# A change to a kernel

A Trainium2 kernel in raw Bass. Each change is traced through the code before it is run; then its result is given, and at the end why.

## The inputs

From the reference program:

~~~python
D_MODEL = 2048
BATCH = 1
SEQ = 512
DEPTH = 1
CHUNK = 64
HEAD_DIM = 64
SWA_Q_HEADS = D_MODEL // 128
SWA_KV_HEADS = SWA_Q_HEADS // 4
SWA_WINDOW = 128
SWA_WINDOW_CHUNKS = SWA_WINDOW // CHUNK
SB_HEADS = D_MODEL // 128
SB_BLOCK = 128
N_MEM = 256
X_HEADS = 4
X_HEAD_DIM = 128
FFN_HIDDEN = -(-8 * D_MODEL // 768) * 256
ROPE_THETA = 10000.0
NORM_EPS = 1e-6
NEG_INF = -1e30
SWA_Q_W = SWA_Q_HEADS * HEAD_DIM
SWA_KV_W = SWA_KV_HEADS * HEAD_DIM
SB_W = SB_HEADS * HEAD_DIM
IN_SPLITS = (SWA_Q_W, SWA_Q_W + SWA_KV_W, SWA_Q_W + 2 * SWA_KV_W,
             SWA_Q_W + 2 * SWA_KV_W + SB_W, SWA_Q_W + 2 * SWA_KV_W + 2 * SB_W)
IN_WIDTH = SWA_Q_W + 2 * SWA_KV_W + 3 * SB_W
kernel_name = "hybrid_swa_sink_stickbreaking_gated_block"
_drawn_inputs = setup_inputs
def setup_inputs(seed: int = 0) -> dict:
    key = jax.random.key(seed)
    ks = jax.random.split(key, 24)
    f32 = jnp.float32
    def w(k, shape, fan_in):
        return jax.random.normal(k, shape, f32) * (fan_in ** -0.5)
    def gain(k, shape):
        return 1.0 + 0.02 * jax.random.normal(k, shape, f32)
    x = jax.random.normal(ks[0], (BATCH, SEQ, D_MODEL), f32)
    mem = jax.random.normal(ks[1], (BATCH, N_MEM, D_MODEL), f32)
    offset = jax.random.randint(ks[2], (BATCH, 1), 0, 4096, dtype=jnp.int32)
    positions = (jnp.arange(SEQ, dtype=jnp.int32)[None, :] + offset).astype(jnp.int32)
    return {
        "x": x,
        "mem": mem,
        "positions": positions,
        "norm_mix_g": gain(ks[3], (DEPTH, D_MODEL)),
        "w_in": w(ks[4], (DEPTH, D_MODEL, IN_WIDTH), D_MODEL),
        "sinks": 0.5 * jax.random.normal(ks[5], (DEPTH, SWA_Q_HEADS), f32),
        "w_branch_a": w(ks[6], (DEPTH, SWA_Q_W, D_MODEL), SWA_Q_W),
        "w_branch_b": w(ks[7], (DEPTH, SB_W, D_MODEL), SB_W),
        "w_gate": w(ks[8], (DEPTH, D_MODEL, 2 * D_MODEL), D_MODEL),
        "b_gate": 0.02 * jax.random.normal(ks[9], (DEPTH, 2 * D_MODEL), f32),
        "w_out": w(ks[10], (DEPTH, D_MODEL, D_MODEL), D_MODEL),
        "norm_cross_g": gain(ks[11], (DEPTH, D_MODEL)),
        "norm_mem_g": gain(ks[12], (DEPTH, D_MODEL)),
        "w_xq": w(ks[13], (DEPTH, D_MODEL, X_HEADS * X_HEAD_DIM), D_MODEL),
        "w_xkv": w(ks[14], (DEPTH, D_MODEL, 2 * X_HEADS * X_HEAD_DIM), D_MODEL),
        "w_xo": w(ks[15], (DEPTH, X_HEADS * X_HEAD_DIM, D_MODEL), X_HEADS * X_HEAD_DIM),
        "norm_ffn_g": gain(ks[16], (DEPTH, D_MODEL)),
        "w_gu": w(ks[17], (DEPTH, D_MODEL, 2 * FFN_HIDDEN), D_MODEL),
        "w_down": w(ks[18], (DEPTH, FFN_HIDDEN, D_MODEL), FFN_HIDDEN),
        "final_norm_g": gain(ks[19], (D_MODEL,)),
    }
def setup_inputs(seed=0):
    import zlib
    import numpy as np
    out = dict(_drawn_inputs(seed))
    spreads = {}
    factors = {'norm_mix_g': 6.066,
     'sinks': 8.0,
     'b_gate': 8.0,
     'norm_cross_g': 8.0,
     'norm_mem_g': 8.0,
     'norm_ffn_g': 4.146,
     'final_norm_g': 2.915}
    for name, (base, spread) in spreads.items():
        noise = np.random.default_rng([zlib.crc32(name.encode()), seed]).standard_normal(out[name].shape)
        drawn = base * np.exp(spread * noise) if base else spread * noise
        out[name] = __import__('jax').numpy.asarray(drawn.astype(out[name].dtype))
    for name, factor in factors.items():
        out[name] = (out[name] * factor).astype(out[name].dtype)
    return out
~~~

## The kernel

This version passes the check below. Parts that the changes do not touch are left out, as marked.

~~~python
import numpy as np
from contextlib import ExitStack, contextmanager
import concourse.bass as bass
from concourse import mybir
P = 128
D = 2048
S = 512
KT = D // P
HD = 64
HALF = HD // 2
SWA_HEADS, SWA_KV = D // 128, D // 128 // 4
SWA_W, KV_W = SWA_HEADS * HD, SWA_KV * HD
SB_W = (D // 128) * HD
PAIRS = SB_W // P
MIX_KT = SB_W // P
NM = 256
XH, XD = 4, 128
FFN = -(-8 * D // 768) * 256
UK = 8
RING = 4
AHEAD = RING - 1
GROUP = 4
GROUPS = FFN // P // GROUP
CHUNK = 64
EPS = 1e-6
NEG = -1e30
ROPE_THETA = 10000.0
QT = S // P
U_SB = 0
U_DB = U_SB + PAIRS * 6
# ... lines 31 to 39 stand in the diff
A_DB = PAIRS * 4
# ... lines 41 to 49 stand in the diff
B_GATE = 5 * KT
SINK = B_GATE + 2 * KT
PARAMS = SINK + SWA_HEADS
SB_OFF = (0, 512, 1024, 896)
SB_LEN = tuple(S - P * j for j in range(QT))
SB_COLS = sum(SB_LEN)
ROUND = float(3 << 22)
# ... lines 57 to 60 left out
class Tally:
    def __init__(self, n=0):
        self.n, self.loops = n, []
    def at(self, k=0):
        v = self.n + k
        for i, stride in self.loops:
            v = i * stride + v
        return v
    def add(self, k=1):
        self.n += k
@contextmanager
def repeat(eng, times, strides):
    with eng.Fori(0, times) as i:
        began = [(t, t.n, s) for t, s in strides]
        for t, s in strides:
            t.loops.append((i, s))
        yield i
        for t, n, s in began:
            assert t.n - n == s, (t.n - n, s)
            t.n = n + s * times
            t.loops.pop()
def block_kernel(nc, w, xT, memT, params, rope_const, pos, out):
# ... lines 83 to 85 left out
    with ctx:
        def sb(name, shape, dt, stack=ctx):
            return stack.enter_context(nc.sbuf_tensor(name, shape, dt))
        def sem(name):
            return ctx.enter_context(nc.semaphore(name))
        stat_x = sb("stat_x", [P, 3, 4], F32)
        par = sb("par", [P, PARAMS], F32)
        rc = sb("rc", [P, 2], F32)
        ident = sb("ident", [P, P], F32)
        ones = sb("ones", [P, P], F32)
# ... lines 96 to 98 left out
        rstd = sb("rstd", [P, S], F32)
        sq_sum = sb("sq_sum", [P, S], F32)
        act_hi = sb("act_hi", [P, KT, S], F32R)
        act_lo = sb("act_lo", [P, KT, S], F32R)
        raw = sb("raw", [P, RING, UK * P], F32)
        w_hi = sb("w_hi", [P, RING, UK * P], F32R)
        w_lo = sb("w_lo", [P, RING, UK * P], F32R)
# ... lines 106 to 121 left out
        act2_hi = sb("act2_hi", [P, UK, S], F32R)
        act2_lo = sb("act2_lo", [P, UK, S], F32R)
# ... lines 124 to 135 left out
        qx = sb("qx", [P, XH, S], F32)
        with ExitStack() as a:
            mem = sb("mem", [P, KT, NM], F32, a)
        with ExitStack() as a:
            kx = sb("kx", [P, XH, NM], F32, a)
            vx = sb("vx", [P, 2, XH * XD], F32, a)
            s_x = sb("s_x", [P, 4, NM], F32, a)
            pt_x = sb("pt_x", [P, 2, S], F32, a)
        with ExitStack() as a:
            gt = sb("gt", [P, S], F32, a)
            sg = sb("sg", [P, S], F32, a)
# ... lines 147 to 152 stand in the diff
        hi_done, lo_done = sem("hi_done"), sem("lo_done")
        unit_done = sem("unit_done")
        half_done = sem("half_done")
        acc_free = sem("acc_free")
        par_in, pos_in, mem_in = sem("par_in"), sem("pos_in"), sem("mem_in")
        x_in = [sem(f"x_in{n}") for n in range(4)]
        const_ready, const_r_ready = sem("const_ready"), sem("const_r_ready")
        half_squared, half_summed = sem("half_squared"), sem("half_summed")
# ... lines 161 to 166 stand in the diff
        zb_ready, lb_ready, p_ready = sem("zb_ready"), sem("lb_ready"), sem("p_ready")
        soft_ready = sem("soft_ready")
        p_hi_done, p_lo_done = sem("p_hi_done"), sem("p_lo_done")
        u_ready, a_ready, a_hi_done, a_lo_done = (sem(n) for n in ("u_ready", "a_ready", "a_hi_done", "a_lo_done"))
        o_hi_done = sem("o_hi_done")
        ps_free = sem("ps_free")
        qk_hi_done, qk_lo_done = sem("qk_hi_done"), sem("qk_lo_done")
        vt_ready, tr_done, v_hi_done, v_lo_done = (sem(n) for n in ("vt_ready", "tr_done", "v_hi_done", "v_lo_done"))
        sig_ready, mix_ready = sem("sig_ready"), sem("mix_ready")
        ang_ready, trig_ready = sem("ang_ready"), sem("trig_ready")
        rot_ready, qa_ready = sem("rot_ready"), sem("qa_ready")
        s_done, max_ready, exp_ready, prob_ready = (sem(n) for n in ("s_done", "max_ready", "exp_ready", "prob_ready"))
        ptr_done, pt_ready = sem("ptr_done"), sem("pt_ready")
        hid_hi = sem("hid_hi")
        hid_lo = sem("hid_lo")
        gain_ready, out_ready, stored = sem("gain_ready"), sem("out_ready"), sem("stored")
        act_step, dve_step = sem("act_step"), sem("dve_step")
        def act_tile(k):
            return act_hi[:, k, :], act_lo[:, k, :]
        def hc_tile(k):
            return act_tile(k) if k < UK else (act2_hi[:, k - UK, :], act2_lo[:, k - UK, :])
        def o_tile(k):
            return o_hi[:, k, :], o_lo[:, k, :]
        def act2_tile(k):
            return act2_hi[:, k, :], act2_lo[:, k, :]
        mem_hi_v = act_hi[:, UK:KT, :].rearrange("p a (b n) -> p (a b) n", n=NM)
        mem_lo_v = act_lo[:, UK:KT, :].rearrange("p a (b n) -> p (a b) n", n=NM)
        def mem_tile(k):
            return mem_hi_v[:, k, :], mem_lo_v[:, k, :]
        def f(ap):
            return ap.bitcast(F32)
        block = ctx.enter_context(nc.Block())
        @block.sync
        def _(sp):
# ... lines 201 to 211 left out
        def _(pool):
            step = Tally()
            def link(ins):
                ins.then_inc(sq_ready, 1)
                step.add()
                pool.wait_ge(sq_ready, step.at())
# ... lines 218 to 220 left out
            nc.gpsimd.memset(ones[:], 1.0).then_inc(const_ready, 1)
# ... lines 222 to 238 left out
            nc.gpsimd.tensor_copy(sq_sum[:, 0:1], sq_sum[:, 0:1]).then_inc(sq_done, 1)
            pool.wait_ge(acc_free, A_SWA)
# ... lines 241 to 249 left out
            nc.gpsimd.tensor_copy(mem_stat[:, 0:1], mem_stat[:, 0:1]).then_inc(sq_done, 1)
            def x_squares(first_out):
                pool.wait_ge(acc_free, first_out + 1)
                link(nc.gpsimd.memset(sq_sum[:], 0.0))
                with repeat(pool, KT, [(step, 2)]) as m:
                    pool.wait_ge(acc_free, m + (first_out + 1))
                    squares(x[:, m, :], rstd[:], sq_sum[:])
# ... lines 257 to 263 stand in the diff
            for c in range(4):
                act.dma_start(x[:, 4 * c:4 * c + 4, :], xT[:, 4 * c:4 * c + 4, :]).then_inc(x_in[c], 16)
            hd, step, pair, out_no, tr = Tally(), Tally(), Tally(), Tally(), Tally()
            def link(ins):
                ins.then_inc(act_step, 1)
                step.add()
                act.wait_ge(act_step, step.at())
            converted = Tally()
            def convert():
# ... lines 273 to 278 left out
                if converted.loops or converted.n >= RING:
                    act.wait_ge(unit_done, converted.at(1 - RING))
                nc.scalar.activation(w_hi[:, s, :], raw[:, s, :], ACT.Copy).then_inc(hi_done, 1)
                converted.add()
            def units(n=1):
                for _ in range(n):
                    convert()
            def x_square(m):
                if m in OTHER_TILES:
# ... lines 288 to 290 left out
                    nc.scalar.activation(pf[n % 2][:, 0:S], x[:, m, :], ACT.Square).then_inc(half_squared, 1)
            convert()
            act.wait_ge(par_in, 16)
            for c in range(4):
                act.wait_ge(x_in[c], 16)
                for m in range(4 * c, 4 * c + 4):
                    nc.scalar.activation(act_hi[:, m, :], x[:, m, :], ACT.Copy,
                                         scale=par[:, G_MIX + m:G_MIX + m + 1]).then_inc(h_hi, 1)
# ... lines 299 to 305 left out
            def std(n, bank, dst, width):
                act.wait_ge(stat_done, n)
                if n == 1:
                    act.wait_ge(const_ready, 4)
                nc.scalar.activation(dst[:, 0:width], bank[:, 0:width], ACT.Sqrt, bias=eps_t[:, 0:1],
                                     scale=1.0 / D).then_inc(std_ready, 1)
# ... lines 312 to 316 left out
            def p_high(par_):
                act.wait_ge(p_ready, hd.at(1 + par_))
                nc.scalar.activation(pa_hi[par_][:], pf[par_][:], ACT.Copy).then_inc(p_hi_done, 1)
# ... lines 320 to 329 left out
            def read_out():
                act.wait_ge(acc_free, out_no.at(1))
                out_no.add()
# ... lines 333 to 415 left out
            swa = Tally()
# ... lines 417 to 434 left out
            def swa_pt(t, hf):
                act.wait_ge(ptr_done, 2 * t + hf + 1)
                nc.scalar.activation(pt_a[:], ps[hf][:, 0:2 * S], ACT.Copy).then_inc(pt_ready, 1)
            def swa_o(t, hf):
                act.wait_ge(pv_done, 2 * PAIRS + 2 * t + hf + 1)
# ... lines 440 to 469 left out
            def merged_high(first, n):
                with act.Fori(first, first + n) as m:
                    act.wait_ge(mix_ready, m + 1)
                    nc.scalar.activation(act_hi[:, m, :], merged[:, m, :], ACT.Copy).then_inc(mg_hi, 1)
            def merged_begun():
                act.wait_ge(unit_done, U_OUT - 2)
# ... lines 476 to 478 left out
            act.wait_ge(unit_done, U_OUT)
            for c in range(4):
                act.dma_start(x[:, 4 * c:4 * c + 4, :], xT[:, 4 * c:4 * c + 4, :]).then_inc(x_in[c], 16)
            act.dma_start(mem[:], memT).then_inc(mem_in, 16)
# ... lines 483 to 485 left out
            def x_high(dst, m, gain):
                read_out()
                nc.scalar.activation(dst, x[:, m, :], ACT.Copy, scale=par[:, bass.ds(m + gain, 1)])\
                    .then_inc(h_hi, 1)
            for half, dst in ((0, act_hi), (1, act2_hi)):
                with repeat(act, 2, [(converted, 4), (out_no, 4)]) as i:
# ... lines 492 to 509 stand in the diff
                    last = nc.scalar.activation(s_x[:, n, :], ps[h % 2][:, n * NM:(n + 1) * NM], ACT.Exp,
                                                bias=stat_x[:, 1, n:n + 1], scale=XD ** -0.5,
# ... lines 512 to 517 stand in the diff
            def x_o(h):
                act.wait_ge(pv_done, hd.at(1))
                nc.scalar.activation(act2_hi[:, h, :], ps[h % 2][:, 2 * S:3 * S], ACT.Copy).then_inc(o_hi_done, 1)
# ... lines 521 to 556 stand in the diff
        def _(dve):
            hd, step, pair, out_no, tr, sig = Tally(), Tally(), Tally(), Tally(), Tally(), Tally()
            converted, swa, hid = Tally(), Tally(), Tally()
            def link(ins):
                ins.then_inc(dve_step, 1)
                step.add()
                dve.wait_ge(dve_step, step.at())
            def units(n=1):
                for _ in range(n):
                    s = converted.n % RING
                    dve.wait_ge(hi_done, converted.at(1))
                    nc.vector.tensor_tensor(w_lo[:, s, :], raw[:, s, :], f(w_hi[:, s, :]), ALU.subtract)\
                        .then_inc(lo_done, 1)
                    converted.add()
            def output():
                a = acc[out_no.n % 2]
                out_no.add()
                return a
            unit = Tally()
            def rstd_of(n, dst, width):
                dve.wait_ge(std_ready, n)
                nc.vector.reciprocal(dst[:, 0:width], dst[:, 0:width]).then_inc(rstd_ready, 1)
                dve.wait_ge(rstd_ready, n)
            def scale_out(dst, k=2):
                unit.add(k)
                dve.wait_ge(unit_done, unit.at())
                nc.vector.tensor_tensor(dst, output()[:], rstd[:], ALU.mult).then_inc(acc_free, 1)
            nc.vector.memset(stat_x[:, 2, :], 0.0).then_inc(hid_lo, 1)
            for n in range(2):
                nc.vector.memset(stat_x[:, n, :], 0.0).then_inc(ps_free, 1)
            dve.wait_ge(const_ready, 4)
            nc.vector.tensor_copy(ones_r[:], ones[:]).then_inc(const_r_ready, 1)
# ... lines 589 to 591 left out
            def x_low(dst, hi, m, gain):
                dve.wait_ge(h_hi, h.at(1))
                nc.vector.scalar_tensor_tensor(dst, x[:, m, :], par[:, bass.ds(m + gain, 1)], f(hi),
                                               ALU.mult, ALU.subtract).then_inc(h_lo, 1)
                h.add()
# ... lines 597 to 806 left out
            def swa_o(t, hf):
# ... lines 808 to 814 left out
                last.then_inc(ps_free, 1)
# ... lines 816 to 831 left out
            for t in range(PAIRS):
# ... lines 833 to 840 left out
                else:
                    dve.wait_ge(qa_ready, PAIRS + 2)
# ... lines 843 to 852 left out
            def add_out(m):
                nc.vector.tensor_tensor(x[:, m, :], x[:, m, :], output()[:], ALU.add).then_inc(acc_free, 1)
            for c in range(4):
                dve.wait_ge(x_in[c], 32)
                for b in range(4):
                    units()
                    unit.add()
                    dve.wait_ge(unit_done, unit.at())
                    add_out(4 * c + b)
            for half, hi, lo in ((0, act_hi, act_lo), (1, act2_hi, act2_lo)):
                with repeat(dve, 2, [(converted, 4), (unit, 4), (out_no, 4), (h, 4)]) as i:
                    for b in range(4):
                        units()
                        unit.add()
# ... lines 867 to 893 stand in the diff
            units(2)
            kv_out(kx[:, 3, :])
            def x_max(n):
                dve.wait_ge(s_done, swa.at(1))
                link(nc.vector.reduce_max(stat_x[:, 0, :], ps[n % 2][:, 0:4 * NM].rearrange("p (a b) -> p a b", a=4),
                                          AX.X))
                nc.vector.tensor_scalar(stat_x[:, 1, :], stat_x[:, 0, :], -XD ** -0.5, None, ALU.mult)\
                    .then_inc(max_ready, 1)
            def x_prob(n):
                dve.wait_ge(exp_ready, swa.at(1))
                link(nc.vector.reciprocal(stat_x[:, 0, :], stat_x[:, 2, :]))
                nc.vector.tensor_tensor(s_x[:], s_x[:], stat_x[:, 0, :].unsqueeze(2).broadcast_to([P, 4, NM]),
                                        ALU.mult).then_inc(prob_ready, 1)
                swa.add()
            def x_o(n):
                dve.wait_ge(o_hi_done, hd.at(1))
                nc.vector.tensor_tensor(act2_lo[:, n, :], ps[n % 2][:, 2 * S:3 * S], f(act2_hi[:, n, :]),
                                        ALU.subtract).then_inc(ps_free, 1)
                hd.add()
# ... lines 913 to 915 left out
            x_prob(0)
            units(2)
            kv_out(vt[:, NM:2 * NM])
            units(2)
            dve.wait_ge(tr_done, PAIRS + 3)
            kv_out(vt[:, 0:NM])
            v_out(0, XD, vx[:, :, 0:2 * XD].rearrange("p a (h b) -> p h a b", h=2))
# ... lines 923 to 968 stand in the diff
                    for n in range(KT // 2):
                        down(2 * n, n < KT // 2 - AHEAD)
                else:
# ... lines 972 to 981 stand in the diff
                nc.vector.scalar_tensor_tensor(x[:, m, :], x[:, m, :], par[:, bass.ds(m + G_FINAL, 1)], rstd[:],
                                               ALU.mult, ALU.mult).then_inc(out_ready, 1)
        @block.tensor
        def _(pe):
            u, out_no, hd, tr, swa = Tally(), Tally(), Tally(), Tally(), Tally()
            half, hid = Tally(), Tally()
            def output():
                a = acc[out_no.n % 2]
                if out_no.loops or out_no.n >= 2:
                    pe.wait_ge(acc_free, out_no.at(-1))
                out_no.add()
                return a
# ... lines 994 to 999 left out
            def unit(dst, tiles, start, stop, arrive=None):
                s = u.n % RING
                pe.wait_ge(lo_done, u.at(1))
                for k, (ah, al) in enumerate(tiles):
                    if arrive:
                        pe.wait_ge(*arrive(k))
                    wh, wl = (t[:, s, P * k:P * (k + 1)] for t in (w_hi, w_lo))
                    nc.tensor.matmul(dst, wh, ah, start=start and k == 0, stop=False)
                    nc.tensor.matmul(dst, wh, al, start=False, stop=False)
# ... lines 1009 to 1028 stand in the diff
                for n in range(2):
                    unit(dst, [tile(UK * n + k) for k in range(UK)], n == 0, n == 1,
                         arrive and (lambda k, n=n: arrive(UK * n + k)))
            def stat(n, squares, bank, src, width):
                pe.wait_ge(sq_done, squares)
                nc.tensor.matmul(bank[:, 0:width], ones[:], src[:, 0:width], start=True, stop=True)\
                    .then_inc(stat_done, 1)
            def scores(n):
                if n == 0:
                    pe.wait_ge(qk_lo_done, hd.at(2))
                pe.wait_ge(ps_free, hd.at(n + 1))
# ... lines 1040 to 1055 left out
            def values(n):
                if n == 0:
                    pe.wait_ge(acc_free, v_out_no.at())
# ... lines 1059 to 1065 left out
                last.then_inc(pv_done, 1)
# ... lines 1067 to 1073 left out
            def sb_last():
                scores(0)
                scores(1)
                pe.wait_ge(acc_free, out_no.at())
# ... lines 1078 to 1107 left out
            first, second = ([act_tile(UK * n + k) for k in range(UK)] for n in range(2))
# ... lines 1109 to 1150 left out
            def swa_turn(t, hf):
                pe.wait_ge(prob_ready, 2 * t + hf + 1)
# ... lines 1153 to 1156 left out
            def swa_values(t, hf):
                pe.wait_ge(pt_ready, 2 * t + hf + 1)
                pe.wait_ge(ps_free, 2 * PAIRS + 2 * t + hf + 1)
# ... lines 1160 to 1168 left out
                last.then_inc(pv_done, 1)
# ... lines 1170 to 1195 left out
            def out_units(n, turns):
                with repeat(pe, turns, [(u, 4), (out_no, 4)]):
                    for b in range(4):
                        unit(output()[:], [act_tile(UK * n + k) for k in range(UK)], True, True)
            for b in range(4):
                unit(output()[:], first, True, True, (lambda k: (mg_lo, k + 1)) if b == 0 else None)
            out_units(0, KT // 4 - 1)
            pe.wait_ge(mg_lo, KT)
# ... lines 1204 to 1211 stand in the diff
                panel(mem_tile, NM)
            def x_scores(n):
                for t in range(QT):
                    last = nc.tensor.matmul(ps[n % 2][:, NM * t:NM * (t + 1)], qx[:, n, P * t:P * (t + 1)],
# ... lines 1216 to 1235 stand in the diff
            pe.wait_ge(acc_free, out_no.at())
            panel(mem_tile, NM)
            def v_turn():
                dst = output()
                for b in range(4):
                    last = nc.tensor.transpose(dst[:, P * b:P * (b + 1)], vt[:, P * b:P * (b + 1)], ident[:])
                last.then_inc(tr_done, 1)
            v_turn()
# ... lines 1244 to 1277 stand in the diff
    if halves_outside:
        b = b.reshape(k // P // UK, UK, P, n // P, P).transpose(0, 3, 2, 1, 4)
    else:
        b = b.transpose(2, 0, 1, 3).reshape(-1, UK, P, P).transpose(0, 2, 1, 3)
    return b.reshape(-1, P, UK * P)
def columns(m, n):
    return m[:, P * n:P * (n + 1)]
# ... lines 1285 to 1287 left out
def gates_and_branches(w_gate, w_branch):
    gates, branches = ([stream(columns(w, m)) for m in range(KT)] for w in (w_gate, w_branch))
    parts = gates[:2]
    for m in range(0, KT, 2):
        parts += branches[m:m + 2] + gates[m + 2:m + 4]
    return parts
def weight_stream(w_in, w_gate, w_a, w_b, w_out, w_xq, w_xkv, w_xo, w_gu, w_down):
    qa, ka, va, qb, kb, vb = np.split(w_in, np.cumsum([SWA_W, KV_W, KV_W, SB_W, SB_W]), axis=1)
    qa = qa.reshape(D, SWA_HEADS, HD)[:, HEADS].reshape(D, SWA_W)
    w_a = w_a.reshape(SWA_HEADS, HD, D)[HEADS].reshape(SWA_W, D)
    parts = [stream(columns(m, p)) for p in range(PAIRS) for m in (qb, kb, vb)]
# ... lines 1299 to 1305 stand in the diff
            parts += [stream(columns(w_gu, g * GROUP + t)), stream(columns(w_gu, FFN // P + g * GROUP + t))]
        parts += [stream(w_down[width * g:width * (g + 1)])]
    return np.concatenate(parts)
def tiles(v):
    return v.reshape(-1, P).T
def kernel(x, mem, positions, norm_mix_g, w_in, sinks, w_branch_a, w_branch_b, w_gate, b_gate, w_out,
           norm_cross_g, norm_mem_g, w_xq, w_xkv, w_xo, norm_ffn_g, w_gu, w_down, final_norm_g):
# ... lines 1313 to 1338 left out
~~~

## The check

Each version is built for the chip and then run in the instruction-level simulator with its race detector on. The run must end, and the outputs must be finite and agree with the reference within bounds. A version can fail by a data race, a semaphore race, a deadlock, NaN or inf, wrong values, a read of memory that it has not written, or a refusal by the build. The simulator fills memory that was never written with NaN and refuses most reads of bytes that still belong to an earlier tile. The race detector takes semaphore waits and drains, with what follows from them, as order. Queue order serves between TensorE's matmuls and transposes, except in the row-tile case below; on another engine it does not order a compute instruction's write after an earlier compute instruction's read, whatever the distance. It also counts as data races, when nothing orders them, two engines on one PSUM bank and 32-partition quadrant, reads included; two matmuls from different row tiles of one tiling mode into one bank and quadrant; and two Pool instructions in which different Q7 cores both read or both write the same 16 partitions, the cores being counted from each operand's start partition. A wait on an engine's compute instruction covers its earlier compute instructions. Most reads of SBUF or PSUM bytes last written under another tensor's name are refused, padding included.

## Change 1, to the kernel above

~~~diff
--- before.py
+++ after.py
@@ -31,9 +31,8 @@
 U_SWA = U_DB + KT * 3
 U_DA = U_SWA + 4 * 2 + PAIRS * 2
 U_OUT = U_DA + KT * 3
-U_XQ = U_OUT + KT * 2
-U_XKV = U_XQ + XH * 2
-U_XO = U_XKV + 2 * XH * 2
+U_X = U_OUT + KT * 2
+U_XO = U_X + 3 * XH * 2
 U_FFN = U_XO + KT // 2
 FFN_UNITS = GROUP * 4 + KT // 2
 UNITS = U_FFN + GROUPS * FFN_UNITS
@@ -41,9 +40,8 @@
 A_SWA = A_DB + KT * 2
 A_DA = A_SWA + 6 + PAIRS
 A_OUT = A_DA + KT * 2
-A_XQ = A_OUT + KT * 2
-A_XKV = A_XQ + XH
-A_XO = A_XKV + 2 * XH + 2
+A_X = A_OUT + KT * 2
+A_XO = A_X + 3 * XH + 2
 A_FFN = A_XO + KT
 A_END = A_FFN + GROUPS * (GROUP * 2 + KT)
 G_MIX, G_CROSS, G_MEM, G_FFN, G_FINAL = (KT * n for n in range(5))
@@ -147,6 +145,7 @@
         va_t = tuple(s_a[:, 2 * n:2 * n + 2, :].rearrange("p a b -> p (a b)") for n in range(2))
         gate_b, gate_a = (scaled, vt), (ra, rb)
         sq_half = scaled
+        square_tmp = (gt, sg)
         acc = [ctx.enter_context(nc.psum_tensor(f"acc{n}", [P, S], F32)) for n in range(2)]
         ps = [ctx.enter_context(nc.psum_tensor(f"ps{n}", [P, 3 * S], F32)) for n in range(2)]
         raw_in = [sem(f"raw_in{n}") for n in range(RING)]
@@ -161,6 +160,7 @@
         h_hi, h_lo = sem("h_hi"), sem("h_lo")
         mg_hi, mg_lo = sem("mg_hi"), sem("mg_lo")
         mem_hi, mem_lo = sem("mem_hi"), sem("mem_lo")
+        squared, squares_added = sem("squared"), sem("squares_added")
         sq_ready, sq_done = sem("sq_ready"), sem("sq_done")
         stat_done, std_ready, rstd_ready = sem("stat_done"), sem("std_ready"), sem("rstd_ready")
         z_done, t_done, pv_done = sem("z_done"), sem("t_done"), sem("pv_done")
@@ -257,7 +257,6 @@
                 nc.gpsimd.tensor_copy(sq_sum[:, 0:1], sq_sum[:, 0:1]).then_inc(sq_done, 1)
             x_squares(A_OUT + KT)
             x_squares(A_XO)
-            x_squares(A_END - KT)
         @block.scalar
         def _(act):
             act.dma_start(par[:], params).then_inc(par_in, 16)
@@ -492,18 +491,20 @@
                     for b in range(4):
                         units()
                         x_high(dst[:, i * 4 + b, :], i * 4 + (b + UK * half), G_CROSS)
-            act.wait_ge(unit_done, U_XQ)
+            act.wait_ge(unit_done, U_X)
             act.wait_ge(mem_in, 16)
-            for p in range(XH):
-                units(2)
-                with act.Fori(4 * p, 4 * p + 4) as m:
+            def mem_high(first, n):
+                with act.Fori(first, first + n) as m:
                     nc.scalar.activation(mem_hi_v[:, m, :], mem[:, m, :], ACT.Copy,
                                          scale=par[:, bass.ds(m + G_MEM, 1)]).then_inc(mem_hi, 1)
-                if p == 0:
-                    std(2, ps[0], rstd, S)
-            units(3)
+            mem_high(0, KT // 2)
+            units()
+            mem_high(KT // 2, KT // 2)
+            units()
+            std(2, ps[0], rstd, S)
+            units(2)
             std(3, ps[1], mem_stat, NM)
-            units(5)
+            units(6)
             def x_exp(h):
                 act.wait_ge(max_ready, swa.at(1 + h))
                 for n in range(4):
@@ -512,6 +513,8 @@
                                                 accum_out=stat_x[:, 2, n:n + 1])
                 last.then_inc(exp_ready, 1)
             def x_pt(h):
+                if h:
+                    act.wait_ge(pv_done, 4 * PAIRS + h)
                 act.wait_ge(ptr_done, swa.at(1 + h))
                 nc.scalar.activation(pt_x[:], ps[h % 2][:, 0:2 * S].rearrange("p (a b) -> p a b", a=2), ACT.Copy)\
                     .then_inc(pt_ready, 1)
@@ -521,36 +524,61 @@
                 hd.add()
             x_exp(0)
             units(8)
-            out_no.add(2 * XH + 2)
-            for h in range(XH):
+            x_pt(0)
+            units(2)
+            for h in range(1, XH - 1):
+                x_exp(h)
+                units()
                 x_pt(h)
-                if h + 1 < XH:
-                    x_exp(h + 1)
-                x_o(h)
-            out_no.add(XH)
-            with repeat(act, KT // 8, [(converted, 4), (out_no, 8)]) as i:
-                for b in range(4):
+                units()
+            x_o(0)
+            x_o(1)
+            x_exp(XH - 1)
+            x_o(2)
+            x_pt(XH - 1)
+            x_o(3)
+            out_no.n = A_XO
+            for n in range(KT // 2):
+                units()
+                for m in (2 * n, 2 * n + 1):
+                    x_high(act_hi[:, m, :], m, G_FFN)
+            def hidden(t, first=False):
+                if first:
                     units()
-                    for n in range(2):
-                        x_high(act_hi[:, i * 8 + (2 * b + n), :], i * 8 + (2 * b + n), G_FFN)
-            std(4, ps[0], rstd, S)
-            def ffn(last):
-                with repeat(act, GROUP, [(converted, 4), (out_no, 2)]) as t:
+                    std(4, ps[0], rstd, S)
+                    units()
+                    nc.scalar.preload_act_table_set("sigmoid_and_others")
+                else:
                     units(2)
-                    read_out()
-                    nc.scalar.activation(sg[:], gt[:], ACT.Sigmoid).then_inc(sig_ready, 1)
-                    units(2)
-                    read_out()
-                    nc.scalar.activation(act2_hi[:, t, :], gt[:], ACT.Copy).then_inc(hid_hi, 1)
+                read_out()
+                nc.scalar.activation(sg[:], gt[:], ACT.Sigmoid).then_inc(sig_ready, 1)
+                units(2)
+                read_out()
+                nc.scalar.activation(act2_hi[:, t, :], gt[:], ACT.Copy).then_inc(hid_hi, 1)
+            def final_square(m):
+                read_out()
+                if m > 2:
+                    act.wait_ge(squares_added, m - 2)
+                nc.scalar.activation(square_tmp[m % 2][:] if m else sq_sum[:], x[:, m, :], ACT.Square)\
+                    .then_inc(squared, 1)
+            def ffn(first=0, last=False):
+                with repeat(act, GROUP - first, [(converted, 4), (out_no, 2)]) as t:
+                    hidden(t + first)
                 if last:
-                    units(KT // 2 - AHEAD)
+                    for n in range(KT // 2):
+                        if n < KT // 2 - AHEAD:
+                            units()
+                        final_square(2 * n)
+                        final_square(2 * n + 1)
                 else:
                     with repeat(act, 2, [(converted, 4)]):
                         units(4)
                     out_no.add(KT)
-            with repeat(act, GROUPS - 1, [(converted, FFN_UNITS), (out_no, GROUP * 2 + KT)]):
-                ffn(False)
-            ffn(True)
+            hidden(0, True)
+            ffn(first=1)
+            with repeat(act, GROUPS - 2, [(converted, FFN_UNITS), (out_no, GROUP * 2 + KT)]):
+                ffn()
+            ffn(last=True)
             assert converted.n == UNITS
             std(5, ps[1], rstd, S)
         @block.vector
@@ -867,27 +895,25 @@
                         dve.wait_ge(unit_done, unit.at())
                         add_out(i * 4 + (b + UK * half))
                         x_low(lo[:, i * 4 + b, :], hi[:, i * 4 + b, :], i * 4 + (b + UK * half), G_CROSS)
-            mems = Tally()
-            for p in range(XH):
-                units(2)
-                with repeat(dve, 4, [(mems, 1)]) as i:
-                    dve.wait_ge(mem_hi, mems.at(1))
-                    nc.vector.scalar_tensor_tensor(mem_lo_v[:, i + 4 * p, :], mem[:, i + 4 * p, :],
-                                                   par[:, bass.ds(i + (4 * p + G_MEM), 1)],
-                                                   f(mem_hi_v[:, i + 4 * p, :]), ALU.mult, ALU.subtract)\
-                        .then_inc(mem_lo, 1)
-                    mems.add()
-                if p == 0:
-                    rstd_of(2, rstd, S)
-                scale_out(qx[:, p, :])
+            def mem_low(first, n):
+                with dve.Fori(first, first + n) as m:
+                    dve.wait_ge(mem_hi, m + 1)
+                    nc.vector.scalar_tensor_tensor(mem_lo_v[:, m, :], mem[:, m, :], par[:, bass.ds(m + G_MEM, 1)],
+                                                   f(mem_hi_v[:, m, :]), ALU.mult, ALU.subtract).then_inc(mem_lo, 1)
+            mem_low(0, KT // 2)
+            units()
+            mem_low(KT // 2, KT // 2)
+            units()
+            rstd_of(2, rstd, S)
+            scale_out(qx[:, 0, :])
+            units(2)
             def kv_out(dst):
                 unit.add(2)
                 dve.wait_ge(unit_done, unit.at())
                 nc.vector.tensor_tensor(dst, output()[:, 0:NM], mem_stat[:], ALU.mult).then_inc(acc_free, 1)
-            units(3)
             rstd_of(3, mem_stat, NM)
             kv_out(kx[:, 0, :])
-            units(1)
+            units(2)
             kv_out(kx[:, 1, :])
             units(2)
             kv_out(kx[:, 2, :])
@@ -923,46 +949,74 @@
             units(2)
             kv_out(vt[:, NM:2 * NM])
             v_out(1, XD, vx[:, :, 2 * XD:4 * XD].rearrange("p a (h b) -> p h a b", h=2))
-            for n in range(XH):
-                if n + 1 < XH:
-                    x_max(n + 1)
-                    x_prob(n + 1)
-                x_o(n)
-            with repeat(dve, KT // 8, [(converted, 4), (unit, 4), (out_no, 8), (h, 8)]) as i:
-                for b in range(4):
+            units()
+            scale_out(qx[:, 1, :])
+            units()
+            for n in range(1, XH - 1):
+                x_max(n)
+                x_prob(n)
+                units(2)
+                scale_out(qx[:, n + 1, :])
+            x_o(0)
+            x_max(XH - 1)
+            x_o(1)
+            x_prob(XH - 1)
+            x_o(2)
+            x_o(3)
+            for m in range(KT):
+                if m % 2 == 0:
                     units()
-                    for n in range(2):
-                        m = i * 8 + (2 * b + n)
-                        dve.wait_ge(half_done if n == 0 else unit_done, unit.at(1 - (0 if n else U_XO)))
-                        add_out(m)
-                        x_low(act_lo[:, m, :], act_hi[:, m, :], m, G_FFN)
+                dve.wait_ge(half_done if m % 2 == 0 else unit_done, unit.at(1 - (0 if m % 2 else U_XO)))
+                add_out(m)
+                if m:
+                    x_low(act_lo[:, m - 1, :], act_hi[:, m - 1, :], m - 1, G_FFN)
+                if m % 2:
                     unit.add()
-            rstd_of(4, rstd, S)
+            x_low(act_lo[:, KT - 1, :], act_hi[:, KT - 1, :], KT - 1, G_FFN)
             half = Tally(KT // 2)
-            def ffn(last):
-                with repeat(dve, GROUP, [(converted, 4), (unit, 4), (out_no, 2), (sig, 1), (step, 2), (hid, 1)]) as t:
+            def hidden(t, first=False):
+                if first:
+                    units()
+                    rstd_of(4, rstd, S)
+                    units()
+                else:
                     units(2)
-                    dve.wait_ge(hid_lo, hid.at(1))
-                    scale_out(gt[:])
-                    dve.wait_ge(sig_ready, sig.at(1))
-                    link(nc.vector.tensor_tensor(gt[:], gt[:], sg[:], ALU.mult))
-                    link(nc.vector.tensor_tensor(gt[:], gt[:], rstd[:], ALU.mult))
-                    sig.add()
-                    units(2)
-                    unit.add(2)
-                    dve.wait_ge(unit_done, unit.at())
-                    nc.vector.tensor_tensor(gt[:], gt[:], output()[:], ALU.mult).then_inc(acc_free, 1)
-                    dve.wait_ge(hid_hi, hid.at(1))
-                    nc.vector.tensor_tensor(act2_lo[:, t, :], gt[:], f(act2_hi[:, t, :]), ALU.subtract)\
-                        .then_inc(hid_lo, 1)
-                    hid.add()
+                dve.wait_ge(hid_lo, hid.at(1))
+                scale_out(gt[:])
+                dve.wait_ge(sig_ready, sig.at(1))
+                link(nc.vector.tensor_tensor(gt[:], gt[:], sg[:], ALU.mult))
+                link(nc.vector.tensor_tensor(gt[:], gt[:], rstd[:], ALU.mult))
+                sig.add()
+                units(2)
+                unit.add(2)
+                dve.wait_ge(unit_done, unit.at())
+                nc.vector.tensor_tensor(gt[:], gt[:], output()[:], ALU.mult).then_inc(acc_free, 1)
+                dve.wait_ge(hid_hi, hid.at(1))
+                nc.vector.tensor_tensor(act2_lo[:, t, :], gt[:], f(act2_hi[:, t, :]), ALU.subtract)\
+                    .then_inc(hid_lo, 1)
+                hid.add()
+            def add_final_square(m):
+                if 1 <= m < KT - 1:
+                    dve.wait_ge(squared, m + 1)
+                    if m > 1:
+                        dve.wait_ge(squares_added, m - 1)
+                    nc.vector.tensor_tensor(sq_sum[:], sq_sum[:], square_tmp[m % 2][:], ALU.add)\
+                        .then_inc(squares_added, 1)
+            def ffn(first=0, last=False):
+                with repeat(dve, GROUP - first, [(converted, 4), (unit, 4), (out_no, 2), (sig, 1), (step, 2),
+                                                 (hid, 1)]) as t:
+                    hidden(t + first)
                 def down(m, split):
                     if split:
                         units()
                     dve.wait_ge(half_done, half.at(1))
                     add_out(m)
+                    if last:
+                        add_final_square(m - 1)
                     dve.wait_ge(unit_done, unit.at(1))
                     add_out(m + 1)
+                    if last:
+                        add_final_square(m)
                     unit.add()
                     half.add()
                 if last:
@@ -972,10 +1026,12 @@
                     with repeat(dve, 2, [(converted, 4), (unit, 4), (out_no, 8), (half, 4)]) as i:
                         for b in range(4):
                             down(i * 8 + 2 * b, True)
-            with repeat(dve, GROUPS - 1, [(converted, FFN_UNITS), (unit, FFN_UNITS), (out_no, GROUP * 2 + KT),
+            hidden(0, True)
+            ffn(first=1)
+            with repeat(dve, GROUPS - 2, [(converted, FFN_UNITS), (unit, FFN_UNITS), (out_no, GROUP * 2 + KT),
                                           (sig, GROUP), (step, 2 * GROUP), (hid, GROUP), (half, KT // 2)]):
-                ffn(False)
-            ffn(True)
+                ffn()
+            ffn(last=True)
             assert out_no.n == A_END and unit.n == UNITS and converted.n == UNITS
             rstd_of(5, rstd, S)
             with dve.Fori(0, KT) as m:
@@ -1009,20 +1065,26 @@
                     last = nc.tensor.matmul(dst, wl, ah, start=False, stop=stop and k == UK - 1)
                 last.then_inc(unit_done, 1)
                 u.add()
-            def two_outputs(hidden=None):
+            def two_outputs(ready=None, value=None):
                 s = u.n % RING
                 pe.wait_ge(lo_done, u.at(1))
-                for n in range(2):
-                    dst = output()[:]
-                    for k in range(GROUP):
-                        if hidden is not None and n == 0 and k % (GROUP - 1) == 0:
-                            pe.wait_ge(hid_lo, hidden + (1 if k else 0))
-                        ah, al = act2_tile(k)
-                        wh, wl = (t[:, s, P * (GROUP * n + k):P * (GROUP * n + k + 1)] for t in (w_hi, w_lo))
-                        nc.tensor.matmul(dst, wh, ah, start=k == 0, stop=False)
-                        nc.tensor.matmul(dst, wh, al, start=False, stop=False)
-                        last = nc.tensor.matmul(dst, wl, ah, start=False, stop=k == GROUP - 1)
-                    last.then_inc(unit_done if n else half_done, 1)
+                order = [(n, k) for n in range(2) for k in range(GROUP)]
+                if ready:
+                    pe.wait_ge(ready, value)
+                    order = [(n, k) for n, k in order if k < GROUP - 1] + [(0, GROUP - 1), (1, GROUP - 1)]
+                dst = {}
+                for n, k in order:
+                    if k == 0:
+                        dst[n] = output()[:]
+                    if ready and (n, k) == (0, GROUP - 1):
+                        pe.wait_ge(ready, value + 1)
+                    ah, al = act2_tile(k)
+                    wh, wl = (t[:, s, P * (GROUP * n + k):P * (GROUP * n + k + 1)] for t in (w_hi, w_lo))
+                    nc.tensor.matmul(dst[n], wh, ah, start=k == 0, stop=False)
+                    nc.tensor.matmul(dst[n], wh, al, start=False, stop=False)
+                    last = nc.tensor.matmul(dst[n], wl, ah, start=False, stop=k == GROUP - 1)
+                    if k == GROUP - 1:
+                        last.then_inc(unit_done if n else half_done, 1)
                 u.add()
             def panel(tile, width=S, arrive=None):
                 dst = output()[:, 0:width]
@@ -1204,8 +1266,6 @@
             out_units(1, KT // 4)
             panel(hc_tile, arrive=lambda k: (h_lo, KT + k + 1))
             stat(2, 3, ps[0], sq_sum, S)
-            for _ in range(XH - 1):
-                panel(hc_tile)
             panel(mem_tile, NM, arrive=lambda k: (mem_lo, k + 1))
             stat(3, 2, ps[1], mem_stat, NM)
             for _ in range(XH - 1):
@@ -1216,20 +1276,19 @@
                                             kx[:, n, :], start=True, stop=True)
                 last.then_inc(s_done, 1)
             def x_turn(n):
-                pe.wait_ge(prob_ready, swa.at(1))
+                pe.wait_ge(prob_ready, 2 * PAIRS + n + 1)
                 for b in range(2):
                     for t in range(QT):
                         last = nc.tensor.transpose(ps[n % 2][:, S * b + P * t:S * b + P * (t + 1)],
                                                    s_x[:, t, P * b:P * (b + 1)], ident[:])
                 last.then_inc(ptr_done, 1)
             def x_values(n):
-                pe.wait_ge(pt_ready, swa.at(1))
+                pe.wait_ge(pt_ready, 2 * PAIRS + n + 1)
                 for b in range(2):
                     last = nc.tensor.matmul(ps[n % 2][:, 2 * S:3 * S], vx[:, b, XD * n:XD * (n + 1)], pt_x[:, b, :],
                                             start=b == 0, stop=b == 1)
                 last.then_inc(pv_done, 1)
-                swa.add()
-            pe.wait_ge(acc_free, A_XKV + XH)
+            pe.wait_ge(acc_free, A_X + 1 + XH)
             x_scores(0)
             panel(mem_tile, NM)
             panel(mem_tile, NM)
@@ -1244,34 +1303,58 @@
             panel(mem_tile, NM)
             pe.wait_ge(acc_free, out_no.at())
             v_turn()
-            x_scores(1)
-            for n in range(XH):
+            x_turn(0)
+            x_first, x_second = ([hc_tile(UK * n + k) for k in range(UK)] for n in range(2))
+            dst = output()[:]
+            unit(dst, x_first, True, False)
+            pe.wait_ge(acc_free, out_no.at(-1))
+            x_values(0)
+            unit(dst, x_second, False, True)
+            for n in range(1, XH - 1):
+                pe.wait_ge(acc_free, out_no.at())
+                x_scores(n)
+                dst = output()[:]
+                unit(dst, x_first, True, False)
                 x_turn(n)
-                if n == 0:
-                    pe.wait_ge(acc_free, out_no.at())
+                unit(dst, x_second, False, True)
+                if n == 1:
+                    x_values(n)
+            pe.wait_ge(acc_free, out_no.at())
+            x_scores(XH - 1)
+            for n in (XH - 2, XH - 1):
+                if n == XH - 1:
+                    x_turn(n)
+                pe.wait_ge(ps_free, 4 * PAIRS + n + 1)
                 x_values(n)
-                if n + 2 < XH:
-                    pe.wait_ge(ps_free, 4 * PAIRS + n + 3)
-                    x_scores(n + 2)
-            pe.wait_ge(ps_free, 4 * PAIRS + XH + 2)
-            with repeat(pe, KT // 8, [(u, 4), (out_no, 8)]):
-                for b in range(4):
-                    two_outputs()
-            stat(4, 4, ps[0], sq_sum, S)
-            pe.wait_ge(h_lo, 3 * KT)
-            def ffn():
-                with repeat(pe, GROUP, [(u, 4), (out_no, 2)]):
+            two_outputs(ps_free, 4 * PAIRS + 2 + XH - 1)
+            for _ in range(KT // 2 - 1):
+                two_outputs()
+            def ffn_first():
+                panel(act_tile, arrive=lambda k: (h_lo, 2 * KT + k + 1))
+                stat(4, 4, ps[0], sq_sum, S)
+                panel(act_tile)
+            def ffn(turns=GROUP):
+                with repeat(pe, turns, [(u, 4), (out_no, 2)]):
                     panel(act_tile)
                     panel(act_tile)
                 hid.add(GROUP)
                 with repeat(pe, 2, [(u, 4), (out_no, 8)]):
                     for b in range(4):
-                        two_outputs(hid.at() if b == 0 else None)
-            with repeat(pe, GROUPS - 1, [(u, FFN_UNITS), (out_no, GROUP * 2 + KT), (hid, GROUP)]):
+                        if b == 0:
+                            two_outputs(hid_lo, hid.at())
+                        else:
+                            two_outputs()
+            ffn_first()
+            ffn(GROUP - 1)
+            with repeat(pe, GROUPS - 2, [(u, FFN_UNITS), (out_no, GROUP * 2 + KT), (hid, GROUP)]):
                 ffn()
             ffn()
             assert out_no.n == A_END and u.n == UNITS
-            stat(5, 5, ps[1], sq_sum, S)
+            pe.wait_ge(squares_added, KT - 2)
+            nc.tensor.matmul(ps[1][:, 0:S], ones[:], sq_sum[:], start=True, stop=False)
+            pe.wait_ge(squared, KT)
+            nc.tensor.matmul(ps[1][:, 0:S], ones[:], square_tmp[(KT - 1) % 2][:], start=False, stop=True)\
+                .then_inc(stat_done, 1)
 def stream(m, halves_outside=False):
     k, n = m.shape
     b = m.reshape(k // P, P, n // P, P)
@@ -1299,7 +1382,7 @@
     parts += gates_and_branches(w_gate[:, D:], w_b)
     parts += [stream(columns(va, 0)), stream(columns(va, 1)), stream(ka), stream(qa)]
     parts += gates_and_branches(w_gate[:, :D], w_a)
-    parts += [stream(w_out, True), stream(w_xq), stream(w_xkv), stream(w_xo)]
+    parts += [stream(w_out, True), stream(w_xq[:, :XD]), stream(w_xkv), stream(w_xq[:, XD:]), stream(w_xo)]
     width = GROUP * P
     for g in range(GROUPS):
         for t in range(GROUP):
~~~

### Trace

1. The hunks in order.
- Constants: U_XQ/U_XKV merge into U_X, and A_XQ/A_XKV into A_X.
- Names: `square_tmp = (gt, sg)`; semaphores `squared` and `squares_added`.
- Pool: the last `x_squares` is removed.
- ACT cross part: memory conversions regrouped, `x_pt` gains a `pv_done` wait, and x_exp/x_pt/x_o are interleaved with `units`.
- ACT FFN: unrolled output-projection loop, `hidden`, `final_square`, a table preload.
- DVE: `mem_low`, three late `scale_out(qx[...])`, `x_low` delayed by one tile, `add_final_square`.
- PE: `two_outputs` reordered; the query panels of heads 1 to 3 move after the memory panels and interleave with attention; the FFN's first panel waits per tile; the last sum takes two matmuls into ps[1].
- Weights: w_xq split at XD.

2. Do the unit counts agree with the stream? The stream gives 2 units for head 0's query, 16 for w_xkv, 6 for the other queries: 24. U_XO = U_X + 3*4*2 = U_X + 24. ACT converts 1+1+2+6, then 8, 2, and two turns of 2: 10+8+2+4 = 24. PE runs 1 query panel, 8 memory panels and 3 query panels, also 24 units. The counts agree.

3. Is the conversion lead known? The last FFN group converts only `KT // 2 - AHEAD` = 5 of its 8 down units, and `converted.n == UNITS` holds afterwards. The earlier FFN groups convert 16+8 = FFN_UNITS each and the output projection converts 8. So at the end of ACT's two-turn loop converted.n = U_XO + 3, and the last convert there has index U_XO + 2. Its wait, `act.wait_ge(unit_done, converted.at(1 - RING))`, asks for U_XO + 2 - 3 = U_XO - 1.

4. Final squares: is each temporary safe to reuse? m=0 writes sq_sum; `std(4)` on ACT already followed the matmul that read it. m=1 writes sg and m=2 writes gt, each after `read_out()` on an add_out that follows DVE's last use of gt and sg. m=3 waits squares_added 1, the add that read sg; m=4 waits 2, the add that read gt; m=15 waits 13, the last add that read sg. DVE adds m=1..14, making 14 = KT-2. PE waits 14, then squared 16, and reads `square_tmp[1]` = sg, written by m=15. Every square enters once.

5. Could that exchange deadlock? In the down turn for m=2, DVE's add_final_square(1) needs squared 2. ACT's squares 0 and 1 need only add_out(0) and add_out(1), which DVE issued in the previous turn. ACT's next `units()` comes after them and waits on earlier PE units. No cycle appears.

6. Memory conversion: the mem tiles occupy act_hi[:, 8:16]; the query panels read `hc_tile`, which is act_hi[:, 0:8] and act2_hi/act2_lo[:, 0:8]. The late query panels therefore survive the memory conversion, but they keep act2_hi alive much longer than before, up to the second half of head 3's panel: `unit(dst, x_second, False, True)` reads hc_tile(8..15) = act2 tiles 0..7.

7. Who next writes act2_hi? ACT's x_o: `nc.scalar.activation(act2_hi[:, h, :], ps[h % 2][:, 2 * S:3 * S], ACT.Copy)`. Its only wait is `act.wait_ge(pv_done, hd.at(1))`, so for head 0 pv_done 4*PAIRS+1. PE sends that increment from `x_values(0)`, between the halves of head 1's query panel. It says nothing of head 3's panel. Does something earlier on ACT's queue cover it?

8. PE by hand. n=1: x_scores(1), first half of query 2, x_turn(1), second half, x_values(1). n=2: x_scores(2), first half of query 3 (unit index U_XO-2), x_turn(2), second half of query 3 (unit index U_XO-1). That second half completes as unit_done = U_XO.

9. ACT by hand. h=1: x_exp(1), convert, x_pt(1), convert. h=2: x_exp(2), convert U_XO+1, x_pt(2), convert U_XO+2. Then `x_o(0)`. x_pt(2) waits pv_done 4*PAIRS+2, from x_values(1), which precedes n=2 on PE, and ptr_done of x_turn(2), which PE issues before the second half. The last convert waits unit_done U_XO-1 by step 3, which covers only the first half of query 3. No printed wait on ACT covers U_XO.

10. Could the raw load behind that last convert carry the order? Unit U_XO+2 reuses the raw slot of unit U_XO-2, whose readers are the ACT copy and DVE subtraction, not PE. The feeding lines are left out, but nothing printed ties that load to unit_done U_XO. DVE's side differs: its x_o(0) follows `scale_out(qx[:, n + 1, :])` for n=2, which waits unit_done U_XO. So act2_lo is protected while act2_hi is not; DVE's x_o waits for ACT's, so it cannot order ACT either.

11. Hence ACT writes act2_hi[:, 0, :] with PE's matmuls on hc_tile(8) unordered, and x_o(1) likewise writes act2_hi[:, 1, :] against hc_tile(9), since pv_done 4*PAIRS+2 is already there. The Trainium skill's overview page says engines run in parallel and synchronize only through semaphores, so order cannot be borrowed from program position. x_o(2) follows x_exp(3), whose scores come after query 3's evacuation, so that later write is ordered.

12. Remaining places, briefly. x_scores(2) writes ps[0] banks 0-1, while head 0's unread values sit in bank 2; x_values(2) waits ps_free 4*PAIRS+3, which DVE's x_o(0) supplies atop the two initial increments. In two_outputs both accumulators are open at once, but they are separate PSUM tensors acc[0] and acc[1], one bank each, and the second `output()` waits for its own buffer.

13. Weighing: the arithmetic and counts close, and no deadlock appears. The unordered overwrite of act2_hi tiles 0 and 1 holds on every schedule as far as semaphore order goes, even if PE usually reads tile 8 in time. The forecast is a data race between ACT's x_o(0) and the last query half-panel on PE.

Verdict before the run: it fails with a data race (chance of passing: 6 in 100).

### Result

The version failed with a data race.

~~~text
RaceCondition: Single-core race (core 0)
WRITE(act2_hi) without proper synchronization with prior op READ(act2_hi) which is PE instruction #6519, but this WRITE is only synchronized with PE instructions through #6516.
Prior Instruction I-9290 :  PE Matmult out=[dt.float32@acc1_set:[[512, 128], [1, 512]]] in=[dt.float32r@act2_hi_set:[[4096, 128], [1, 512]], dt.float32r@w_lo_set+3072:[[4096, 128], [1, 128]]] start_tensor_calc=False stop_tensor_calc=False tile_size=(128, 128) tile_position=(0, 0) 
Current Instruction I-1811 : ACT Activation wait:S[pv_done]>=33 out=[dt.float32r@act2_hi_set:[[4096, 128], [1, 512]]] in=[dt.float32@ps0_set+1024:[[1536, 128], [1, 512]], 0, 1, 0] func=ActivationFunctionType.Copy  update:S[o_hi_done]++1
~~~

## Trying a fix

Steps 8 to 11 found this fault. PE #6519 is the `wl` matmul of query 3's tile 8; #6516 ends `x_turn(2)`. The write waiting `pv_done` 33 is ACT's `x_o(0)`. It needs `unit_done` U_XO first, which covers `x_o(1)` too.

~~~diff
--- before.py
+++ after.py
@@ -532,4 +532,5 @@
                 x_pt(h)
                 units()
+            act.wait_ge(unit_done, U_XO)
             x_o(0)
             x_o(1)
~~~

The new wait orders both early `act2_hi` writes after the last matmul of query 3. ACT has already converted through unit U_XO + 2 and issued `x_pt(2)`, so PE can reach U_XO without `x_o(0)`, and no cycle appears. No count or space changes. The exchanges through `ps_free` and `squares_added` also close on the printed lines. The remaining risk is a second fault in left-out lines or the FFN tail that the first message hid. Chance of passing: 86 in 100.

The patched version passed the check.

The run confirms that the wait closes the race and that no second fault shows in the check; the patched version was not run on a chip. It cures the fault. It gives up only the overlap of ACT's `x_o(0)` and `x_o(1)` with the last half panel. The forecast says the exchanges through `ps_free` "close on the printed lines"; in fact their totals rest partly on left-out increments.

## Why change 1 failed

The rule that decides is the check's own: a write must be ordered by waits after an earlier read on another engine, and a wait on PE covers, of PE's own work, only what PE issued up to the instruction that signals. The Trainium skill's overview page says engines synchronize only through semaphores, so the hazard is real on a chip; whether ACT would actually overtake PE there is not run. Before the change every query panel preceded `x_values(0)` on PE, so the `pv_done` wait protected the same write.

The trace in hindsight. The trace's forecast was right, by the right cause. Steps 7 to 9 decided it: the `pv_done` increment comes too early, and the last convert's wait is "U_XO - 1", 223 of the 224 needed. Step 10 leaned on left-out raw-load lines but claimed only that nothing printed supplies the order; the message bears that out. Step 12's `ps_free` total also rests partly on left-out increments; 2 + 16 + 16 + 1 = 35 agrees with its wait. Step 11's second write, `x_o(1)` against `hc_tile(9)`, is not named by the message; the patched version's wait orders it too. That version keeps the rest of the change, so the doubts on counts, deadlock, squares and ps banks in steps 2 to 5 and 12 are settled for the simulator.

To carry over. When a matmul panel is moved later on TensorE past the instruction whose semaphore frees its operand tiles, recheck each engine that next writes those tiles separately, counting whether its waits reach the last unit that reads them; here DVE's did and ACT's fell one short.
